# A change to a kernel

A Trainium2 kernel in raw Bass. Each change is traced through the code before it is run; then its result is given, and at the end why.

## The inputs

From the reference program:

~~~python
D_MODEL = 1024
BATCH = 1
SEQ = 512
DEPTH = 2
GRID_W = 64
CTX_LEN = 256
D_FF = 4 * D_MODEL
N_MOD = 6
MLA_HEADS = 8
QK_NOPE = 64
QK_ROPE = 32
QK_DIM = QK_NOPE + QK_ROPE
V_DIM = 64
MLA_WIDTH = MLA_HEADS * V_DIM
Q_LORA = 256
KV_LORA = 128
AXIS_DIM = QK_ROPE // 2
ROPE_THETA = 10000.0
Q_BLOCK = 128
SM_SCALE = 1.0 / math.sqrt(QK_DIM)
CONF_WIDTH = 256
CONF_K = 31
SC_WIDTH = 256
SC_K = 3
MIX_WIDTH = MLA_WIDTH + CONF_WIDTH + SC_WIDTH
Q_END = Q_LORA
KV_START = Q_END
KV_END = KV_START + KV_LORA
ROPE_END = KV_END + QK_ROPE
CONF_END = ROPE_END + 2 * CONF_WIDTH
IN_WIDTH = CONF_END + 3 * SC_WIDTH
EPS = 1e-6
DEPTH_2 = 1
HEAD_DIM = 64
ROPE_DIMS = HEAD_DIM // 4
ROPE_THETA_2 = 500000.0
NORM_EPS = 1e-6
NEG_INF = -1e30
NSA_HEADS = 8
NSA_KV_GROUPS = 2
NSA_Q_PER_KV = NSA_HEADS // NSA_KV_GROUPS
CMP_BLOCK = 32
CMP_STRIDE = 16
CMP_HIDDEN = 256
SLC_BLOCK = 64
SLC_TOPN = 16
FORCE_SCORE = 1e3
WIN = 512
NSA_QBLOCK = 64
DIL_PATTERNS = ((128, 1), (512, 4), (2048, 16))
def setup_inputs(seed=0):
    out = dict(first_inputs(seed))
    for name, value in second_inputs(seed + 1).items():
        if name != "x":
            out[name + "_2"] = value
    return out
def setup_inputs(seed=0):
    import zlib
    import numpy as np
    out = dict(_drawn_inputs(seed))
    spreads = {}
    factors = {'g_q': 4.124,
     'conf_dw_b': 3.534,
     'conf_ln_b': 4.733,
     'norm1_g_2': 4.546,
     'nsa_q_norm_2': 8.0,
     'nsa_k_norm_2': 8.0,
     'cmp_pe_k_2': 6.522,
     'dil_q_norm_2': 8.0,
     'dil_k_norm_2': 8.0,
     'cmp_pe_v_2': 6.922,
     'norm2_g_2': 8.0}
    for name, (base, spread) in spreads.items():
        noise = np.random.default_rng([zlib.crc32(name.encode()), seed]).standard_normal(out[name].shape)
        drawn = base * np.exp(spread * noise) if base else spread * noise
        out[name] = __import__('jax').numpy.asarray(drawn.astype(out[name].dtype))
    for name, factor in factors.items():
        out[name] = (out[name] * factor).astype(out[name].dtype)
    return out
~~~

## The kernel

This version passes the check below. Parts that the changes do not touch are left out, as marked.

~~~python
from contextlib import ExitStack
import numpy as np
import concourse.bass as bass
from concourse import mybir
ALU = mybir.AluOpType
ACT = mybir.ActivationFunctionType
AX = mybir.AxisListType
F32 = mybir.dt.float32
FR = mybir.dt.float32r
U32 = mybir.dt.uint32
EPS = 1e-6
NEG = -1e30
LAT = (0, 512)
MOMENTS = (0, 192, 512)
# ... lines 15 to 20 stand in the diff
C_N1, C_N2, C_QN, C_KN, C_DQ, C_DK = 0, 8, 16, 17, 20, 23
UW = 16 + 512 + 16 + 256 + 16
Z_KINDS = ["kv", "kr", "q0", "q1", "g0", "a0", "g1", "a1", "h0", "c0", "h1", "c1", "b0", "b1"]
Z2_KINDS = ["kvc0", "kvc1", "q0", "q1", "q2", "q3", "ks", "kw"]
NAT = [slice(128 * i, 128 * i + 128) for i in range(4)]
STRIDED = [slice(a, 512, 4) for a in range(4)]
PART_OF = {event: part for part, events in {
    "att_products": ("k_mm", "q_mm", "v_mm", "rot", "scores", "turned", "values", "pair", "turned_sums", "center"),
    "sparse_products": ("hid_mm", "hidt_mm", "kz_mm", "vcm_mm", "gate_mm", "bones", "rot2", "bs_mm", "bt_mm", "ns_mm", "nt_mm", "no_mm"),
# ... lines 30 to 36 stand in the diff
    "sparse_evicted": ("bs_exp", "ptc", "ns_exp", "ns_turned", "yn"),
    "dilated_evicted": ("mg", "ds_exp", "ds_turned", "yd"),
    "route_evicted": ("qp", "keys", "g_exp", "chosen", "g"),
    "mix_evicted": ("z_act", "m_hi", "y", "relu", "act_hi", "down0"),
    "peer_evicted": ("gelu", "w_hi", "pd0"),
# ... lines 42 to 48 stand in the diff
    "head_rows": ("rope_scaled", "rope_sin", "rope_cos", "rope_add", "blocks"),
    "sparse_rows": ("bs_masked", "bs_max", "bs_less", "bs_sum", "bs_recip", "bs_gate", "bs_gated", "bs_ready",
# ... lines 51 to 57 left out
class Signal:
    def __init__(self, sem, step):
        self.sem, self.step, self.value, self.at = sem, step, 0, {}
# ... lines 61 to 63 left out
class Engine:
    def __init__(self, k, e):
        self.k, self.e, self.seen, self.recent, self.split_to = k, e, {}, None, -1
    def wait_ge(self, name, key):
        if self.k.counting:
            return
        part = PART_OF.get(name, name)
        s = self.k.signals[part]
        value = s.at[name, key]
        if self.seen.get(part, 0) < value:
            self.seen[part] = value
            self.e.wait_ge(s.sem, value)
    def done(self, name, key, step=1):
        part = PART_OF.get(name, name)
        s = self.k.signals.get(part)
        if s is None:
            s = self.k.signals[part] = Signal(self.k.nc.alloc_semaphore(f"s_{part}"), step)
        s.value += step
        assert self.k.counting or s.at[name, key] == s.value, (name, key)
        s.at[name, key] = s.value
        if step == 1:
            self.recent = (name, key)
        return s.sem, step
# ... lines 87 to 94 left out
class Ring:
    def __init__(self, bufs):
        self.bufs, self.at = bufs, {}
        self.begin()
    def begin(self):
        self.free, self.held = [(i, ()) for i in range(len(self.bufs))], {}
    def take(self, eng, key, *ends):
        i, before = self.free.pop(0)
        for end in before:
            eng.wait_ge(*end)
        self.at[key] = self.bufs[i]
        if ends:
            self.free.append((i, ends))
        else:
            self.held[key] = i
        return self.bufs[i]
    def give(self, key, *ends):
        self.free.append((self.held.pop(key), ends))
    def of(self, key):
        return self.at.get(key, self.bufs[0])
class Linear:
    def __init__(self, name, nslab, K, ncol, segs, hh, hl, ready, ends, side=1, order=None):
        self.name, self.nslab, self.K, self.ncol, self.hh, self.hl = name, nslab, K, ncol, hh, hl
        self.segs = segs if callable(segs) else lambda c: segs
        self.ready, self.ends, self.side, self.order = ready, ends, side, order or list(range(K))
# ... lines 120 to 132 left out
class Room:
    def __init__(self, nc, at):
        self.nc, self.at = nc, at
    def tensor(self, name, shape, dt=F32):
# ... lines 137 to 139 left out
        t = self.nc.alloc_sbuf_tensor_at(name, shape, dt, offset=self.at)
        self.at += (size + 31) // 32 * 32
        return t
def memory(k, nc, io):
# ... lines 144 to 151 stand in the diff
    k.WKV = nc.alloc_sbuf_tensor_at("WKV", [128, 1024], F32, offset=base.at)
    k.td = [new(f"TD{i}", [128, 768]) for i in range(2)]
    k.rs = [new(f"RS{i}", [128, 768]) for i in range(2)]
    k.epsc = new("epsc", [128, 1])
    k.ident = new("ident", [128, 128])
    k.ones = new("ones", [128, 128])
# ... lines 158 to 162 left out
    k.cols = [new(f"cols{i}", [128, 165]) for i in range(2)]
    k.MODs = [new(f"MODs{i}", [128, 48, 2]) for i in range(2)]
    k.mrow = [new(f"mrow{i}", [128, 256]) for i in range(2)]
    k.csil = new("csil", [128, 48])
    k.AB = new("AB", [128, 6, 8, 2])
# ... lines 168 to 176 left out
    k.U = new("U", [128, 2, UW])
    k.CH = new("CH", [128, 2, UW])
    k.g2 = [new(f"G2{i}", [128, 768]) for i in range(2)]
    k.AHm = nc.alloc_sbuf_tensor_at("AHm", [128, 4, 768], FR, offset=r.at)
    k.ALm = nc.alloc_sbuf_tensor_at("ALm", [128, 4, 768], FR, offset=r.at + 12288)
# ... lines 182 to 189 stand in the diff
    k.V = new("V", [128, 6, 512])
    k.qr = [new(f"QR{i}", [96, 768]) for i in range(2)]
# ... lines 192 to 280 left out
def plan_slabs(k, io):
    plan = []
    mods = [[("mod", l, s) for s in range(25)] for l in range(2)]
    k.mods = {}
    def put(name, i, src):
        plan.append((name, i, True, src))
    def mod(m):
        if m[2] < 24:
            plan.append((m[0:2], m[2], False, io["w_mod"][m[1], m[2]]))
    def woven(name, n, src, rest, each):
        for i in range(n):
            put(name, i, src(i))
            now = [rest.pop(0) for _ in range(min(each(i), len(rest)))]
# ... lines 294 to 301 stand in the diff
        woven(("w_o", l), 4, lambda s: io["w_o"][l, s], rest, lambda s: 1)
        rest = mods[1] if l == 0 else []
        for g in range(8):
            woven(("up", l, g), 2, lambda s: io["w1"][l, 2 * g + s], rest, lambda s: min(g, 1))
            woven(("down", l, g), 2, lambda s: io["w2"][l, 2 * g + s], rest, lambda s: min(g, 1))
    def plain(name, n, src):
# ... lines 308 to 331 left out
    k.slab_of = {(name, i): n for n, (name, i, _, _) in enumerate(plan)}
    k.split_at = [n for n, p in enumerate(plan) if p[2]]
    k.ordinal = {n: i for i, n in enumerate(k.split_at)}
    k.slab_end = {}
def both(l):
    return [LAT, CTX] if l == 0 else [LAT]
def which(s0):
    return 0 if s0 < 512 else 1
def landed_slab(n):
# ... lines 341 to 371 stand in the diff
    if n >= len(k.plan) or not k.plan[n][2] or n <= act.split_to or n in quarters_of(k):
        return
# ... lines 374 to 381 stand in the diff
        return
# ... lines 383 to 399 stand in the diff
        p = k.psum.take(pe, ("mod", l, s))
        w = place_of(k, n)[:, :].rearrange("p (k n) -> p k n", k=8)
        pe.wait_ge("csil", 0)
        pe.wait_ge(*landed_slab(n))
        for kk in range(8):
            q = 32 * (kk % 4)
            mm = pe.e.matmul(p[q:q + 32, 0:256], k.csil[:, 2 * kk:2 * kk + 32], w[:, kk, :], start=(kk < 4), stop=(kk >= 4),
                             tile_position=(0, q))
        mm.then_inc(*pe.done("mod_mm", (l, s)))
    for q in mod_closes(l, s):
        tensor_mod_close(k, pe, l, q)
def tensor_mod_close(k, pe, l, s):
# ... lines 412 to 418 stand in the diff
    if s == 24:
        return
# ... lines 421 to 432 stand in the diff
        vector_mod_close(k, dve, l, q)
def vector_mod_close(k, dve, l, s):
    p, o = k.psum.of(("mod", l, s)), B_MOD + 2 * s
    dve.wait_ge("mod_col", (l, s))
    m = k.MODs[l][:, 2 * s:2 * s + 2, :]
    dve.e.tensor_reduce(m, p[:, 512:768].rearrange("p (c g r) -> p c r g", c=2, g=4)[:, :, 0:2, :], AX.X,
                        ALU.add).then_inc(*dve.done("mod_sum", (l, s)))
    dve.wait_ge("mod_sum", (l, s))
    dve.e.tensor_tensor(
        m, m, k.cols[l][:, o:o + 2].rearrange("p (c v) -> p c v", v=1).broadcast_to([128, 2, 2]),
        ALU.add).then_inc(*dve.done("mod_set", (l, s)))
def vector_scales(k, dve, l, dst, m, g, plus):
    dve.wait_ge("mod_set", (l, 4 * m + 3))
    for v in range(2):
        dve.e.scalar_tensor_tensor(k.AB[:, dst, :, v], k.MODs[l][:, 8 * m:8 * m + 8, v], plus, k.cols[l][:, g:g + 8],
                                   ALU.add, ALU.mult).then_inc(*dve.done("scale", (l, dst, v)))
def vector_scale_squares(k, dve, l, d):
# ... lines 450 to 456 stand in the diff
        out = {}
# ... lines 458 to 464 stand in the diff
                n = k.slab_of[L.name, c // L.per]
                wh, wl = split_views(k, n, L.K)
                if c not in out:
                    out[c] = ring.take(pe, (L.name, c), *L.ends(c))
                if n not in quarters_of(k):
                    pe.wait_ge("slab_lo", n)
                k.slab_end[n] = (L.name, c)
                cs = slice(128 * (c % L.per), 128 * (c % L.per) + 128)
                for kk in part:
                    first, last = kk == L.order[0], kk == L.order[-1]
                    if n in quarters_of(k):
                        q = 4 * kk // L.K
                        pe.wait_ge("slab_lo", (n, q) if q < 3 else n)
                    pe.wait_ge(*L.ready(kk))
                    for (s0, sn) in L.segs(c):
                        o, z = out[c][:, s0:s0 + sn], slice(s0, s0 + sn)
                        pe.e.matmul(o, wh[:, kk, cs], L.hh[:, kk, z], start=first, stop=False)
                        pe.e.matmul(o, wh[:, kk, cs], L.hl[:, kk, z], start=False, stop=False)
                        mm = pe.e.matmul(o, wl[:, kk, cs], L.hh[:, kk, z], start=False, stop=last)
                if kk == L.order[-1]:
                    mm.then_inc(*pe.done("chunk", (L.name, c)))
        for c in g:
            yield c
        while mods:
            tensor_mod(k, pe, *mods.pop(0)[1:])
def scalar_linear(k, act, L):
    for begun, g in L.groups():
        mods = [m for s in begun for m in k.mods[L.name, s]] + (mods if not begun else [])
        for s in begun:
            scalar_split(k, act, k.slab_of[L.name, s])
# ... lines 495 to 502 left out
def vector_linear(k, dve, L):
    for begun, g in L.groups():
        mods = [m for s in begun for m in k.mods[L.name, s]] + (mods if not begun else [])
# ... lines 506 to 515 left out
def scalar_square(k, act, name, c, src, a, b, squares=None):
    t = (squares or k.TA).take(act, (name, c), ("stat", (name, c)))
    act.e.activation(t[:, a:b], src[:, a:b], ACT.Square).then_inc(*act.done("square", (name, c)))
def scalar_square_summed(k, act, name, c, src, a, b):
    t = k.TA.take(act, (name, c), ("sq_sum", (name, c + 1)) if c < 6 else ("stat", (name, c)))
    act.e.activation(t[:, a:b], src[:, a:b], ACT.Square).then_inc(*act.done("square", (name, c)))
def vector_square_sum(k, dve, name, c, a, b):
    t, before = k.TA.of((name, c)), k.TA.of((name, c - 1))
    dve.wait_ge("square", (name, c))
    if c > 1:
        dve.wait_ge("sq_sum", (name, c - 1))
    dve.e.tensor_tensor(t[:, a:b], t[:, a:b], before[:, a:b], ALU.add).then_inc(*dve.done("sq_sum", (name, c)))
def tensor_stat_sum(k, pe, name, segs, ring=None):
    ring = ring or k.psum
    p = ring.take(pe, ("stat", name), ("rstd_ln", name))
    for c in (6, 7):
        t = k.TA.of((name, c))
        pe.wait_ge(*(("sq_sum", (name, 6)) if c == 6 else ("square", (name, 7))))
        for (s0, sn) in segs:
            mm = pe.e.matmul(p[:, s0:s0 + sn], k.ones[:, :], t[:, s0:s0 + sn], start=(c == 6), stop=(c == 7))
        mm.then_inc(*pe.done("stat", (name, c)))
def tensor_stat(k, pe, name, c, n, segs, ring=None, squares=None, keep=False):
    ring, squares = ring or k.psum, squares or k.TA
    if c == 0:
        ring.take(pe, ("stat", name))
    p, t = ring.of(("stat", name)), squares.of((name, c))
    pe.wait_ge("square", (name, c))
    for (s0, sn) in segs:
        mm = pe.e.matmul(p[:, s0:s0 + sn], k.ones[:, :], t[:, s0:s0 + sn], start=(c == 0), stop=(c == n - 1))
    mm.then_inc(*pe.done("stat", (name, c)))
    if c == n - 1 and not keep:
        ring.give(("stat", name), ("rstd_ln", name))
def scalar_rstd(k, act, name, n, D, segs, ring, *ends):
    scalar_rstd_log(k, act, name, n, D, segs, ring, *ends)
    scalar_rstd_root(k, act, name, segs)
def scalar_rstd_log(k, act, name, n, D, segs, ring, *ends):
    a, b = span(segs)
    p = ring.of(("stat", name))
    r = k.RS.take(act, name, *ends)
    act.wait_ge("stat", (name, n - 1))
    act.e.activation(r[:, a:b], p[:, a:b], ACT.Ln, bias=k.epsc[:, 0:1], scale=1.0 / D).then_inc(*act.done("rstd_ln", name))
def scalar_rstd_root(k, act, name, segs):
    a, b = span(segs)
# ... lines 559 to 566 stand in the diff
            act.wait_ge("norm_t", (name, c, s0))
            for end in free:
                act.wait_ge(*end)
            if shift:
                act.e.activation(hh[:, c, z], t[:, z], ACT.Identity, bias=shift(c, s0)).then_inc(
# ... lines 572 to 578 stand in the diff
            z = slice(s0, s0 + sn)
            b = shift(c, s0) if shift else 0.0
            dve.wait_ge("norm_hi", (name, c, s0))
            for end in free:
                dve.wait_ge(*end)
            i = dve.e.scalar_tensor_tensor(hl[:, c, z], t[:, z], b, hh[:, c, z].bitcast(F32), ALU.add, ALU.subtract)
# ... lines 585 to 597 stand in the diff
    return "norm_t", (name, n - 1, segs[-1][0])
def scalar_y_squares(k, act, y, d, c, segs):
    a, b = span(segs)
    act.wait_ge("scale", (y[1], d, 1))
    over = ("sq_sum", (y, c + 1)) if c < 6 and d == 1 else ("moments", (y, c))
    t = k.TA.take(act, ("yy", y, c), over)
    act.e.activation(t[:, a:b], k.Y[:, c, a:b], ACT.Square).then_inc(*act.done("square", ("yy", y, c)))
    if c < 7 and d == 1:
        t = k.RS.take(act, ("gy", y, c), over)
        for (s0, sn) in segs:
            z, v = slice(s0, s0 + sn), which(s0)
            i = act.e.activation(t[:, z], k.Y[:, c, z], ACT.Square, scale=k.AB[:, d, c, v:v + 1])
        i.then_inc(*act.done("square", ("gy", y, c)))
def vector_xy(k, dve, y, d, c, segs):
    dve.wait_ge("scale", (y[1], d, 1))
    t = k.TD.take(dve, ("xy", y, c), ("sq_sum", (y, c + 1)) if c < 6 else ("moments", (y, c)))
    for (s0, sn) in segs:
# ... lines 615 to 619 left out
    i.then_inc(*dve.done("xy", (y, c)))
def vector_sums(k, dve, y, c, a, b, all_three):
    sums = (("xy", k.TD), ("yy", k.TA), ("gy", k.RS))
    dve.wait_ge("xy", (y, c))
    if all_three:
        dve.wait_ge("square", ("yy", y, c))
        dve.wait_ge("square", ("gy", y, c))
    if c > 1:
        dve.wait_ge("sq_sum", (y, c - 1))
    for kind, ring in sums if all_three else sums[0:1]:
        t, before = ring.of((kind, y, c)), ring.of((kind, y, c - 1))
        i = dve.e.tensor_tensor(t[:, a:b], t[:, a:b], before[:, a:b], ALU.add)
    i.then_inc(*dve.done("sq_sum", (y, c)))
def tensor_moments(k, pe, y, d, l, segs):
    p = k.psum.take(pe, ("moments", y), ("summed", y))
    pe.wait_ge("scale_sq", (l, d))
    for c in (6, 7):
        if c == 6:
            pe.wait_ge("sq_sum", (y, 6))
        for m, o in enumerate(MOMENTS):
            if c == 7:
                pe.wait_ge(*(("xy", (y, 7)) if m == 2 else ("square", ("yy", y, 7))))
            src = k.TD.of(("xy", y, c)) if m == 2 else k.RS.of(("gy", y, 6)) if m == 1 and c == 6 else k.TA.of(("yy", y, c))
            for (s0, sn) in segs:
                v, n, z = which(s0), sn // 4, o + s0 // 4
                w = k.AB[:, (4 + d // 2, d)[m - 1], 7, v:v + 1].broadcast_to([128, 32]) if c == 7 and m > 0 else k.ones[:, 0:32]
                for q in range(4):
                    mm = pe.e.matmul(p[32 * q:32 * q + 32, z:z + n], w, src[:, s0 + n * q:s0 + n * q + n],
                                     start=(c == 6 and m != 1 and s0 == 0), stop=(c == 7 and m > 0 and s0 == segs[-1][0]),
                                     tile_position=(0, 32 * q))
        mm.then_inc(*pe.done("moments", (y, c)))
def tensor_moment(k, pe, y, l, c, segs):
    p = k.psum.of(("moments", y))
    pe.wait_ge("scale_sq", (l, 3))
    pe.wait_ge("square", ("yy", y, c))
    for m, o in enumerate(MOMENTS if c > 5 else MOMENTS[0:2]):
        if m == 2:
            pe.wait_ge(*(("sq_sum", (y, 6)) if c == 6 else ("xy", (y, 7))))
        src = (k.TD.of(("xy", y, c)) if m == 2 else k.TA.of(("yy", y, c)))
        for (s0, sn) in segs:
# ... lines 660 to 667 left out
def tensor_rows(k, pe, names, i, segs):
    p, t = k.psum.take(pe, ("rows", names[i]), ("rstd", names[i])), k.TA.of(("roots", names[0]))
    pe.wait_ge(("inverse1", "inverse2")[i], names[0])
    n, o = sum(sn for _, sn in segs) // 4, 192 * (1 - i)
    for q in range(4):
        mm = pe.e.matmul(p[:, 256 * q:256 * q + n], k.ident[:, 32 * q:32 * q + 1].broadcast_to([128, 128]), t[:, o:o + n],
                         start=True, stop=True)
    mm.then_inc(*pe.done("rows_mm", names[i]))
def scalar_roots(k, act, names, segs, slab, ss):
# ... lines 677 to 684 left out
    act.e.activation(t[:, 576:576 + n], ss[:, 0:n], ACT.Sqrt, bias=k.epsc[:, 0:1],
                     scale=1.0 / 1024).then_inc(*act.done("root2", y))
    for name in names:
        r = k.RS.take(act, name, norm_end(name, 8, segs))
        act.wait_ge("rows_mm", name)
        rows = k.psum.of(("rows", name))[:, :].rearrange("p (q n) -> p q n", q=4)
        for (s0, sn) in segs:
            i = act.e.activation(r[:, s0:s0 + sn].rearrange("p (q n) -> p q n", q=4), rows[:, :, s0 // 4:(s0 + sn) // 4], ACT.Copy)
        i.then_inc(*act.done("rstd", name))
def vector_roots(k, dve, names, segs, xx, ss):
# ... lines 695 to 701 left out
    dve.wait_ge("inverse1", y)
    dve.e.tensor_tensor(u, r, p[:, MOMENTS[1]:MOMENTS[1] + n], ALU.mult).then_inc(*dve.done("gains", (y, 0)))
    dve.wait_ge("gains", (y, 0))
    dve.e.scalar_tensor_tensor(u, p[:, MOMENTS[2]:MOMENTS[2] + n], 2.0, u, ALU.mult, ALU.add).then_inc(*dve.done("gains", (y, 1)))
# ... lines 706 to 708 left out
    dve.e.tensor_tensor(ss[:, 0:n], u, xx[:, 0:n], ALU.add).then_inc(*dve.done("summed", y))
    dve.wait_ge("root2", y)
    dve.e.reciprocal(t[:, 0:n], t[:, 576:576 + n]).then_inc(*dve.done("inverse2", y))
def vector_add_norm_split(k, dve, names, slab, segs, gain, scale, shift, hh, hl, *free):
# ... lines 713 to 715 left out
    def low(c):
        u = k.TD.of((x, c))
        for (s0, sn) in segs:
            z = slice(s0, s0 + sn)
            dve.wait_ge("norm_hi", (x, c, s0))
            for end in free:
                dve.wait_ge(*end)
            i = dve.e.scalar_tensor_tensor(hl[:, c, z], u[:, z], shift(c, s0) if shift else 0.0, hh[:, c, z].bitcast(F32),
                                           ALU.add, ALU.subtract)
        i.then_inc(*dve.done("norm_lo", (x, c)))
    def scaled(c):
        t = k.TD.take(dve, (y, c), ("x_new", (y, c)))
        dve.wait_ge("rstd", y)
        for (s0, sn) in segs:
# ... lines 730 to 732 left out
    def added(c):
        dve.wait_ge("norm_t", (y, c, segs[-1][0]))
        dve.e.tensor_tensor(k.X[:, c, a:b], k.X[:, c, a:b], k.TD.of((y, c))[:, a:b], ALU.add).then_inc(
# ... lines 736 to 739 left out
    for c in range(8):
        u = k.TD.take(dve, (x, c), ("norm_lo", (x, c)))
        dve.wait_ge("rstd", x)
        dve.wait_ge("x_new", (y, c))
        for (s0, sn) in segs:
            z = slice(s0, s0 + sn)
            dve.e.scalar_tensor_tensor(u[:, z], k.X[:, c, z], scale(c, s0), rx[:, z], ALU.mult, ALU.mult).then_inc(
# ... lines 747 to 752 left out
def vector_norm_in_place(k, dve, name, src, segs, gain, key):
    a, b = span(segs)
    r = k.RS.of(name)
    dve.wait_ge("rstd", name)
# ... lines 757 to 759 left out
def sync_start(k, sp, io):
    sp.e.dma_start(k.X[:, :, 0:512], io["xT"]).then_inc(*sp.landed("x_lat"))
    sp.e.dma_start(k.X[:, :, 512:768], io["ctxT"]).then_inc(*sp.landed("x_ctx"))
def pool_start(k, pool, io):
    pool.e.dma_start(k.ident[:, :], io["ident"]).then_inc(*pool.landed("ident"))
    pool.e.dma_start(k.ones[:, :], io["ones"]).then_inc(*pool.landed("ones"))
    for i in range(2):
        pool.e.dma_start(k.cols[i][:, :], io["cols"][i]).then_inc(*pool.landed(f"cols{i}"))
# ... lines 768 to 772 left out
def vector_start(k, dve):
    dve.e.memset(k.epsc[:, :], EPS).then_inc(*dve.done("eps", 0))
    dve.e.memset(k.csil[:, :], 0.0).then_inc(*dve.done("csil_zeroed", 0))
    dve.wait_ge("eps", 0)
    for name in ("cols0", "cols1", "cols2", "cosM", "sinM", "x_lat", "x_ctx"):
# ... lines 778 to 788 stand in the diff
    act.wait_ge("cols1", 0)
# ... lines 790 to 823 stand in the diff
    return lambda c, s0: k.MODs[l][:, 8 * m + c, which(s0):which(s0) + 1]
def padded(buf, c, s0, sn):
# ... lines 826 to 829 left out
def z_linear(k, l):
    return Linear(("w_in", l), 7, 8, 256, lambda c: [LAT, CTX] if c < 2 else both(l), k.HH, k.HL,
# ... lines 832 to 838 stand in the diff
                tensor_stat(k, pe, ("qn", l), j, 2, segs, None, k.ZS)
# ... lines 840 to 844 left out
def scalar_z(k, act, l):
# ... lines 846 to 853 stand in the diff
        kind, p = Z_KINDS[c], k.psum.of((L.name, c))
        if kind[0] in "ac":
# ... lines 856 to 858 left out
        act.wait_ge("chunk", (L.name, c))
# ... lines 860 to 880 left out
        if kind == "g1":
            rows = [(("kvn", l), 128, [LAT, CTX], ("kv_normed", l)), (("qn", l), 256, both(l), ("q_normed", l))]
            for name, D, segs, end in rows:
                scalar_rstd_log(k, act, name, 1 if D == 128 else 2, D, segs, k.psum, end)
            for name, D, segs, end in rows:
                scalar_rstd_root(k, act, name, segs)
# ... lines 887 to 900 stand in the diff
    L = z_linear(k, l)
    for c in vector_linear(k, dve, L):
        kind, p = Z_KINDS[c], k.psum.of((L.name, c))
        if (l, c) == (1, 0):
            for i in range(4):
                vector_split_quarter(k, dve, k.slab_of[L.name, 2], i)
# ... lines 907 to 909 left out
        dve.wait_ge("chunk", (L.name, c))
        dve.wait_ge("z_act", (l, Z_KINDS[c - 1]))
        dve.wait_ge("zeroed", (l, 1))
        for (s0, sn) in L.segs(c):
# ... lines 914 to 942 left out
    scored, turned, outs, pairs, head, done = [], [], [], [], [], 0
# ... lines 944 to 997 left out
def tensor_att(k, pe, l):
    segs = both(l)
    if l == 0:
        tensor_mod_close(k, pe, 0, 21)
    for kind, u in att_order(l):
# ... lines 1003 to 1027 left out
        elif kind == "values":
# ... lines 1029 to 1034 left out
            for b in range(nb):
                for half in range(2):
                    t = nb * half + b
                    mm = pe.e.matmul(o[64 * half:64 * half + 64, q0:q0 + 128], k.V[:, k0 // 128 + t, 64 * h:64 * h + 64],
                                     ptb[:, 128 * t:128 * t + 128], start=(b == 0), stop=(b == nb - 1),
                                     tile_position=(0, 64 * half))
# ... lines 1041 to 1043 left out
        elif kind == "pair":
# ... lines 1045 to 1047 left out
            for (s0, sn) in segs:
                for half in range(2):
                    mm = pe.e.matmul(p[64 * half:64 * half + 64, s0:s0 + sn], k.fold[:, :],
                                     k.OT.of((l, 2 * u + half))[:, s0:s0 + sn], start=True, stop=True,
                                     tile_position=(0, 64 * half))
# ... lines 1053 to 1055 left out
            for q in range(nq):
                for half in range(2):
                    n = nq * (2 * u + half) + q
                    mm = pe.e.matmul(p[64 * half:64 * half + 64, 128 * q:128 * q + 128],
                                     k.MX[:, 1, n:n + 1].broadcast_to([128, 64]), k.ident[:, :], start=True, stop=True,
                                     tile_position=(0, 64 * half))
# ... lines 1062 to 1082 left out
    segs = both(l)
# ... lines 1084 to 1087 left out
        for (s0, sn) in (LAT, CTX):
# ... lines 1089 to 1094 left out
        for (s0, sn) in segs:
# ... lines 1096 to 1104 left out
def scalar_att(k, act, l):
    segs = both(l)
    a, b = span(segs)
    act.wait_ge(*z_linear(k, l).end)
    for kind, u in att_order(l):
# ... lines 1110 to 1112 left out
        elif kind == "head":
            h, part = u
# ... lines 1115 to 1121 left out
            elif part == 1:
                qb = k.QR.take(act, (l, h), end)
                act.wait_ge("q_mm", (l, h))
                act.e.activation(qb[:, a:b], k.psum.of(("qh", l, h))[0:96, a:b], ACT.Copy,
                                 scale=SM).then_inc(*act.done("q_head", (l, h)))
# ... lines 1127 to 1168 left out
    segs = both(l)
# ... lines 1170 to 1272 left out
    return k.slab_of[name, max(i for n, i in k.slab_of if n == name)] + 2
def tensor_mix(k, pe, l):
    segs = both(l)
# ... lines 1276 to 1294 left out
    segs = both(l)
# ... lines 1296 to 1298 left out
        for (s0, sn) in segs:
# ... lines 1300 to 1305 left out
    L = o_linear(k, l)
# ... lines 1307 to 1324 left out
        U = up_linear(k, l, g)
# ... lines 1326 to 1351 left out
    segs = both(l)
# ... lines 1353 to 1356 left out
        dve.e.tensor_copy(k.ACC[:, 0:192], k.td[1][:, 256:448]).then_inc(*dve.done("xx_kept", 1))
    for c in range(4, 8):
        for (s0, sn) in segs:
# ... lines 1360 to 1369 left out
    L = o_linear(k, l)
# ... lines 1371 to 1382 left out
        U = up_linear(k, l, g)
# ... lines 1384 to 1508 left out
        for kk in range(8):
# ... lines 1510 to 1539 left out
    L = z2_linear(k)
# ... lines 1541 to 1551 left out
        p, rows = k.psn.take(pe, "gates", ("gate", 0)), k.GIT
# ... lines 1553 to 1558 left out
    L = z2_linear(k)
# ... lines 1560 to 1599 left out
    L = z2_linear(k)
# ... lines 1601 to 1649 left out
    elif i in (5, 6):
# ... lines 1651 to 1672 left out
    elif i in (4, 5, 6):
# ... lines 1674 to 1689 left out
    elif i in (5, 6):
# ... lines 1691 to 1745 left out
        L = dqk_linear(k, hp)
# ... lines 1747 to 1963 left out
    L = mg_linear(k)
# ... lines 1965 to 2131 left out
    def low(c):
        dve.wait_ge("um_hi", c)
        dve.e.scalar_tensor_tensor(k.HL2[:, c, :], k.UP[:, c, :], 0.5, k.HH2[:, c, :].bitcast(F32), ALU.mult,
                                   ALU.subtract).then_inc(*dve.done("um_lo", c))
# ... lines 2136 to 2168 left out
    L = q_linear(k)
# ... lines 2170 to 2402 left out
def sync_early(k, sp, io):
    route = route_order()
    base = k.slab_of[("u", 0), 0]
# ... lines 2406 to 2461 left out
        L = p_linear(k, g)
# ... lines 2463 to 2475 left out
        L = p_linear(k, g)
# ... lines 2477 to 2515 left out
def sync_late(k, sp, io):
    for n in range(k.slab_of[("u", NPRE - 1), 0] + 5, len(k.plan)):
        sync_send(k, sp, n)
    for c in range(8):
        if c >= 4:
            sp.wait_ge(f"out{c % 4}", c - 4)
        sp.wait_ge("x_out", c)
        sp.e.dma_start(io["out"][:, c, :], k.X[:, c, 0:512]).then_inc(*sp.landed(f"out{c % 4}", c))
    for c in range(4, 8):
        sp.wait_ge(f"out{c % 4}", c)
# ... lines 2526 to 2564 left out
def pool_program(k, pool, io):
# ... lines 2566 to 2572 left out
    pool_queries(k, pool, io)
    pool_early(k, pool, io)
# ... lines 2575 to 2581 stand in the diff
    sync_early(k, sp, io)
    sync_late(k, sp, io)
def rings(k):
    k.rings = []
    def ring(bufs):
        k.rings.append(Ring(bufs))
        return k.rings[-1]
    k.psum = ring(k.ps)
    k.psw, k.psn = ring(k.ps[0:2]), ring([p[:, z:z + 512] for p in k.ps[2:4] for z in (0, 512)])
    k.TA, k.TD, k.RS = ring(k.ta), ring(k.td), ring(k.rs)
# ... lines 2592 to 2599 left out
def build(nc, io):
# ... lines 2601 to 2605 left out
    for k.counting in (True, False):
        for ring in k.rings:
# ... lines 2608 to 2611 left out
        pe, act, dve, pool, sp = engines = [Engine(k, e) for e in queues]
# ... lines 2613 to 2674 left out
def lay_out(a):
# ... lines 2676 to 2682 left out
    cols = []
# ... lines 2684 to 2686 left out
        cols.append(np.concatenate([columns(a[n][l]) for n in ("g_pre_mix", "g_post_mix", "g_pre_mlp", "g_post_mlp", "g_q", "g_kv",
                                                              "conf_dw_b", "conf_ln_g", "conf_ln_b", "g_branch")]
                                   + [cw, sw, columns(a["b_mod"][l])], 1))
# ... lines 2690 to 2699 left out
    order = (ch(256) + list(range(320, 416)) + list(range(320, 352)) + ch(0) + ch(128)
# ... lines 2701 to 2710 left out
    order = half(512) + half(640) + half(576) + half(704)
# ... lines 2712 to 2767 left out
~~~

## The check

Each version is built for the chip and then run in the instruction-level simulator with its race detector on. The run must end, and the outputs must be finite and agree with the reference within bounds. A version can fail by a data race, a semaphore race, a deadlock, NaN or inf, wrong values, a read of memory that it has not written, or a refusal by the build. The simulator fills memory that was never written with NaN and refuses most reads of bytes that still belong to an earlier tile.

## Change 1, to the kernel above

~~~diff
--- before.py
+++ after.py
@@ -15,6 +15,7 @@
 CTX = (512, 256)
 SLAB = 2048
 NPRE = 22
+FIRST = (0, 4, 1, 5, 2, 6, 3, 7)
 SM = 1.0 / float(np.sqrt(np.float64(96)))
 G_PRE, G_POST, G_PRE2, G_POST2, G_Q, G_KV, DW_B, LN_G, LN_B, G_BR, CW, SW, B_MOD = (
     0, 8, 16, 24, 32, 34, 35, 37, 39, 41, 49, 111, 117)
@@ -30,7 +31,7 @@
     "dilated_products": ("ds_mm", "dt_mm", "do_mm"),
     "route_products": ("keys_mm", "chosen_mm", "g_mm"),
     "mod_products": ("mod_mm", "mod_col"),
-    "rms_rows": ("square", "rstd_ln", "xx", "rstd", "root1", "root2"),
+    "rms_rows": ("square", "rstd_ln", "xx", "roots", "rstd", "root1", "root2"),
     "sums": ("moments", "rows_mm"),
     "att_evicted": ("k_head", "q_head", "v", "p_exp", "p_turned", "o_out", "sum_rows", "silu"),
     "heads_evicted": ("kvc", "rope_raw", "rope_sq", "rope_ln", "rope_rstd", "vsw", "gate_rows", "gate", "dv", "hid_rows", "hid", "kz", "vcm"),
@@ -42,7 +43,7 @@
     "merge_evicted": ("y_hi", "um_hi"),
     "zeros": ("eps", "csil_zeroed", "fold", "zeroed", "kv_zeroed", "pc_zeroed", "kd_zeroed"),
     "scaled": ("scale", "scale_sq", "gains", "cols_scaled", "mod_sum", "mod_set"),
-    "normed": ("norm_t", "norm_lo", "x_new", "sq_sum", "xy", "inverse1", "inverse2", "summed", "xx_kept", "kv_normed", "q_normed", "branch"),
+    "normed": ("x_sq", "norm_t", "norm_lo", "x_new", "sq_sum", "xy", "inverse1", "inverse2", "summed", "xx_kept", "kv_normed", "q_normed", "branch"),
     "convolved": ("tap", "conv", "centered", "conf_normed"),
     "att_rows": ("row_max", "recip", "o_scaled", "rope_s", "rope_c", "roped", "kr_copy"),
     "mix_rows": ("z_dve", "m_lo", "relu_sq", "act_lo", "down"),
@@ -144,8 +145,10 @@
     base = Room(nc, (nc.sbuf_base + 63) // 64 * 64)
     new = base.tensor
     k.X = new("X", [128, 8, 768])
+    y_at = base.at
     k.Y = new("Y", [128, 8, 768])
     k.stage = [new(f"stage{i}", [128, SLAB]) for i in range(2)]
+    at = base.at
     k.WH = [new(f"WH{i}", [128, SLAB], FR) for i in range(2)]
     k.WL = [new(f"WL{i}", [128, SLAB], FR) for i in range(2)]
     k.ta = [new(f"TA{i}", [128, 768]) for i in range(2)]
@@ -182,8 +185,8 @@
     h = Room(nc, z.at)
     k.HH = h.tensor("HH", [128, 8, 768], FR)
     k.HL = h.tensor("HL", [128, 8, 768], FR)
-    k.first = k.stage + [nc.alloc_sbuf_tensor_at(f"first{n}", [128, SLAB], F32, offset=z.at + 8192 * (n - 2))
-                         for n in range(2, 8)]
+    homes = [at + 8192, at + 24576] + [y_at + 8192 * i for i in range(3)] + [r.at + 8192 * i for i in range(3)]
+    k.first = [nc.alloc_sbuf_tensor_at(f"first{n}", [128, SLAB], F32, offset=o) for n, o in enumerate(homes)]
     new = Room(nc, z.at).tensor
     k.WQ = new("WQ", [128, 2, 768])
     k.tda = [new(f"TDa{i}", [96, 512]) for i in range(2)]
@@ -294,8 +297,8 @@
             k.mods[name, i] = now
             for m in now:
                 mod(m)
-    for m in mods[0][0:8]:
-        mod(m)
+    for s in FIRST:
+        mod(mods[0][s])
     for l in range(2):
         rest = mods[0][8:] if l == 0 else []
         woven(("w_in", l), 7, lambda s: io["w_in"][l, s], rest, lambda s: 2)
@@ -341,31 +344,31 @@
     return f"first{n}" if n < 8 else f"slab{n % 2}", n
 def place_of(k, n):
     return k.first[n] if n < 8 else k.stage[n % 2]
+def buffer_free(k, o):
+    return ("chunk", k.slab_end[k.split_at[o - 2]]) if o >= 2 else ("mod_mm", (0, FIRST[1]))
 def sync_send(k, sp, n):
     if n >= len(k.plan):
         return
     name, i, split, src = k.plan[n]
-    if n in (8, 9):
-        sp.wait_ge("mod_mm", (0, n - 8))
-    elif n >= 10:
+    if n >= 10:
         if k.plan[n - 2][2]:
             sp.wait_ge("slab_lo", n - 2)
         else:
             sp.wait_ge("mod_mm", k.plan[n - 2][0][1:] + (k.plan[n - 2][1],))
     sp.e.dma_start(place_of(k, n)[:, 0:src.shape[-1]], src).then_inc(*sp.landed(*landed_slab(n)))
 def quarters_of(k):
-    return [k.slab_of[name] for name in ((("down", 0, 0), 0), (("down", 1, 0), 0), (("w_in", 1), 2), ("win2", 2))]
+    return [k.slab_of[name] for name in ((("w_in", 0), 0), (("down", 0, 0), 0), (("down", 1, 0), 0), (("w_in", 1), 2), ("win2", 2))]
 def scalar_split_quarter(k, act, n, i):
     act.split_to = n
     o, z = k.ordinal[n], slice(512 * i, 512 * i + 512)
     act.wait_ge(*landed_slab(n))
-    act.wait_ge("chunk", k.slab_end[k.split_at[o - 2]])
+    act.wait_ge(*buffer_free(k, o))
     act.e.activation(k.WH[o % 2][:, z], k.stage[n % 2][:, z], ACT.Copy).then_inc(*act.done("slab_hi", (n, i)))
 def vector_split_quarter(k, dve, n, i):
     dve.split_to = n
     o, z = k.ordinal[n], slice(512 * i, 512 * i + 512)
     dve.wait_ge("slab_hi", (n, i))
-    dve.wait_ge("chunk", k.slab_end[k.split_at[o - 2]])
+    dve.wait_ge(*buffer_free(k, o))
     dve.e.tensor_tensor(k.WL[o % 2][:, z], k.stage[n % 2][:, z], k.WH[o % 2][:, z].bitcast(F32),
                         ALU.subtract).then_inc(*dve.done("slab_lo", n if i == 3 else (n, i)))
 def scalar_split(k, act, n):
@@ -374,8 +377,7 @@
     act.split_to = n
     w, o = k.plan[n][3].shape[-1], k.ordinal[n]
     act.wait_ge(*landed_slab(n))
-    if o >= 2:
-        act.wait_ge("chunk", k.slab_end[k.split_at[o - 2]])
+    act.wait_ge(*buffer_free(k, o))
     act.e.activation(k.WH[o % 2][:, 0:w], k.stage[n % 2][:, 0:w], ACT.Copy).then_inc(*act.done("slab_hi", n))
 def vector_split(k, dve, n):
     if n >= len(k.plan) or not k.plan[n][2] or n <= dve.split_to or n in quarters_of(k):
@@ -383,17 +385,16 @@
     dve.split_to = n
     w, o = k.plan[n][3].shape[-1], k.ordinal[n]
     dve.wait_ge("slab_hi", n)
-    if o >= 2:
-        dve.wait_ge("chunk", k.slab_end[k.split_at[o - 2]])
+    dve.wait_ge(*buffer_free(k, o))
     dve.e.tensor_tensor(k.WL[o % 2][:, 0:w], k.stage[n % 2][:, 0:w], k.WH[o % 2][:, 0:w].bitcast(F32),
                         ALU.subtract).then_inc(*dve.done("slab_lo", n))
 def split_views(k, n, K):
     i, w = k.ordinal[n] % 2, k.plan[n][3].shape[-1]
     return (k.WH[i][:, 0:w].rearrange("p (k n) -> p k n", k=K), k.WL[i][:, 0:w].rearrange("p (k n) -> p k n", k=K))
 def mod_closes(l, s):
-    if s == 0 or (l, s) in ((0, 8), (0, 22)):
-        return []
-    return [6, 7] if (l, s) == (0, 7) else [s - 1]
+    return [] if s == 0 or (l, s) == (0, 22) or (l == 0 and s <= 8) else [s - 1]
+def mod_turn(l, s):
+    return FIRST.index(s) if l == 0 and s < 8 else s
 def tensor_mod(k, pe, l, s):
     if s < 24:
         n = k.slab_of[("mod", l), s]
@@ -412,7 +413,7 @@
     p = k.psum.of(("mod", l, s))
     pe.wait_ge("mod_row", (l, s))
     for j in range(2):
-        mm = pe.e.transpose(p[:, 512 + 128 * j:640 + 128 * j], k.mrow[s % 2][:, 128 * j:128 * j + 128], k.ident[:, :])
+        mm = pe.e.transpose(p[:, 512 + 128 * j:640 + 128 * j], k.mrow[mod_turn(l, s) % 2][:, 128 * j:128 * j + 128], k.ident[:, :])
     mm.then_inc(*pe.done("mod_col", (l, s)))
     k.psum.give(("mod", l, s), ("mod_set", (l, s)))
 def scalar_mod(k, act, l, s):
@@ -421,12 +422,12 @@
     scalar_split(k, act, k.slab_of[("mod", l), s] + 1)
     p = k.psum.of(("mod", l, s))
     act.wait_ge("mod_mm", (l, s))
-    if (l, s) >= (0, 2):
-        act.wait_ge("mod_col", (l, s - 2) if s >= 2 else (l - 1, s + 22))
-    act.e.activation(k.mrow[s % 2][:, :], p[:, 0:256], ACT.Copy).then_inc(*act.done("mod_row", (l, s)))
+    i = mod_turn(l, s)
+    if (l, i) >= (0, 2):
+        before = (l, i - 2) if i >= 2 else (l - 1, i + 22)
+        act.wait_ge("mod_col", (0, FIRST[before[1]]) if before < (0, 8) else before)
+    act.e.activation(k.mrow[mod_turn(l, s) % 2][:, :], p[:, 0:256], ACT.Copy).then_inc(*act.done("mod_row", (l, s)))
 def vector_mod(k, dve, l, s):
-    if (l, s) == (0, 6):
-        vector_split(k, dve, 8)
     if s < 24:
         vector_split(k, dve, k.slab_of[("mod", l), s] + 1)
     for q in mod_closes(l, s):
@@ -450,7 +451,7 @@
     dve.wait_ge("scale", (l, d, 1))
     dve.e.tensor_tensor(k.AB[:, 4 + d // 2, :, :], k.AB[:, d, :, :], k.AB[:, d, :, :], ALU.mult).then_inc(
         *dve.done("scale_sq", (l, d)))
-def tensor_linear(k, pe, L, ring=None):
+def tensor_linear(k, pe, L, ring=None, between=None):
     ring = ring or k.psum
     for begun, g in L.groups():
         mods = [m for s in begun for m in k.mods[L.name, s]] + (mods if not begun else [])
@@ -458,7 +459,9 @@
         each = len(g) > 1 and (L.K == 8 or len(g) == 4)
         parts = [L.order] if len(g) == 1 else [[kk] for kk in L.order] if each else [L.order[:-1], L.order[-1:]]
         for part in parts:
-            if len(g) == 2 and len(part) == 1 and part[0] == L.order[L.K // 2]:
+            if between and g[0] == 0:
+                between(k, pe, part[0])
+            if len(g) == 2 and len(part) == 1 and part[0] == L.order[6 if between else L.K // 2]:
                 while mods:
                     tensor_mod(k, pe, *mods.pop(0)[1:])
             for c in g:
@@ -559,8 +562,10 @@
     r = k.RS.of(name)
     act.wait_ge("rstd_ln", name)
     act.e.activation(r[:, a:b], r[:, a:b], ACT.Exp, scale=-0.5).then_inc(*act.done("rstd", name))
-def scalar_norm_split(k, act, name, n, segs, shift, hh, *free):
+def scalar_norm_split(k, act, name, n, segs, shift, hh, *free, between=None):
     for c in range(n):
+        if between:
+            between(k, act, c)
         for (s0, sn) in segs:
             z = slice(s0, s0 + sn)
             t = k.TD.of((name, c))
@@ -572,7 +577,7 @@
                     *act.done("norm_hi", (name, c, s0)))
             else:
                 act.e.activation(hh[:, c, z], t[:, z], ACT.Copy).then_inc(*act.done("norm_hi", (name, c, s0)))
-def vector_norm_split(k, dve, name, src, segs, scale, shift, hh, hl, *free):
+def vector_norm_split(k, dve, name, src, segs, scale, shift, hh, hl, *free, between=None):
     def low(c):
         t = k.TD.of((name, c))
         for (s0, sn) in segs:
@@ -585,13 +590,17 @@
         i.then_inc(*dve.done("norm_lo", (name, c)))
     r = k.RS.of(name)
     for c, s in enumerate(src):
+        early = between and c > 0 and c % 2 == 0
+        if early:
+            low(c - 1)
+            between(k, dve, c)
         t = k.TD.take(dve, (name, c), ("norm_lo", (name, c)))
         dve.wait_ge("rstd", name)
         for (s0, sn) in segs:
             z = slice(s0, s0 + sn)
             dve.e.scalar_tensor_tensor(t[:, z], s[:, z], scale(c, s0), r[:, z], ALU.mult, ALU.mult).then_inc(
                 *dve.done("norm_t", (name, c, s0)))
-        if c > 0:
+        if c > 0 and not early:
             low(c - 1)
     low(len(src) - 1)
 def norm_end(name, n, segs):
@@ -778,11 +787,27 @@
         dve.wait_ge(name, 0)
     dve.wait_ge("ident", 0)
     dve.e.tensor_tensor(k.fold[:, :], k.ident[:, 0:64], k.ident[:, 64:128], ALU.add).then_inc(*dve.done("fold", 0))
-    for t in (k.U, k.CH):
-        op = dve.e.memset(t[:, :, :], 0.0)
-    op.then_inc(*dve.done("zeroed", (0, 1)))
-    for s in range(8):
-        vector_mod(k, dve, 0, s)
+    for c in range(1, 8, 2):
+        t = k.TD.take(dve, ("x_sq", c), ("stat", (("x", 0), c)))
+        dve.e.tensor_tensor(t[:, :], k.X[:, c, :], k.X[:, c, :], ALU.mult).then_inc(*dve.done("x_sq", c))
+    vector_first_pair(k, dve, 0)
+    for i in range(2):
+        vector_split_quarter(k, dve, 8, i)
+def vector_first_pair(k, dve, j):
+    z = slice(2 * j, 2 * j + 2)
+    for s in (j, 4 + j):
+        vector_mod_close(k, dve, 0, s)
+    dve.wait_ge("mod_set", (0, 4 + j))
+    for v in range(2):
+        op = dve.e.scalar_tensor_tensor(k.AB[:, 0, z, v], k.MODs[0][:, 8 + 2 * j:10 + 2 * j, v], 1.0,
+                                        k.cols[0][:, G_PRE + 2 * j:G_PRE + 2 * j + 2], ALU.add, ALU.mult)
+    op.then_inc(*dve.done("scale", (0, 0, j)))
+def vector_first(k, dve, c):
+    if c == 2:
+        for i in (2, 3):
+            vector_split_quarter(k, dve, 8, i)
+    vector_first_pair(k, dve, c // 2)
+    dve.wait_ge("scale", (0, 0, c // 2))
 def scalar_start(k, act):
     act.wait_ge("eps", 0)
     act.wait_ge("cols0", 0)
@@ -790,34 +815,70 @@
     act.wait_ge("cT", 0)
     act.wait_ge("csil_zeroed", 0)
     act.e.activation(k.csil[:, 0:16], k.cT[:, :, :].rearrange("p k v -> p (k v)"), ACT.Silu).then_inc(*act.done("csil", 0))
+    act.e.preload_act_table_set("natural_log")
     act.wait_ge("x_lat", 0)
     act.wait_ge("x_ctx", 0)
-    for c in range(8):
+    for c in range(0, 8, 2):
         scalar_square(k, act, ("x", 0), c, k.X[:, c, :], 0, 768)
-        if c % 2 == 1:
-            scalar_mod(k, act, 0, c // 2)
-    scalar_rstd(k, act, ("x", 0), 8, 1024, [LAT, CTX], k.psum, norm_end(("x", 0), 8, [LAT, CTX]))
+    p = k.psum.of(("stat", ("x", 0)))
+    t, r = k.RS.take(act, "xx", ("xx_kept", 0)), k.RS.take(act, ("x", 0), norm_end(("x", 0), 8, [LAT, CTX]))
+    act.wait_ge("stat", (("x", 0), 7))
+    act.e.activation(t[:, 192:384], p[:, 0:192], ACT.Ln, bias=k.epsc[:, 0:1], scale=1.0 / 1024).then_inc(
+        *act.done("rstd_ln", ("x", 0)))
+    act.wait_ge("rstd_ln", ("x", 0))
+    act.e.activation(t[:, 192:384], t[:, 192:384], ACT.Exp, scale=-0.5).then_inc(*act.done("roots", 0))
+    scalar_mod(k, act, 0, 0)
     scalar_mod(k, act, 0, 4)
-    r, p = k.RS.take(act, "xx", ("xx_kept", 0)), k.psum.of(("stat", ("x", 0)))
+    act.wait_ge("rows_mm", ("x", 0))
+    rows = k.psum.of(("rows", ("x", 0)))[:, :].rearrange("p (q n) -> p q n", q=4)
     for (s0, sn) in (LAT, CTX):
-        for q in range(4):
-            z, n = slice(32 * q, 32 * q + 32), sn // 4
-            i = act.e.activation(r[z, s0 // 4:s0 // 4 + n], p[z, s0 + n * q:s0 + n * q + n], ACT.Copy)
-    i.then_inc(*act.done("xx", 0))
-    scalar_mod(k, act, 0, 5)
-    scalar_split(k, act, 8)
-    for s in (6, 7):
+        i = act.e.activation(r[:, s0:s0 + sn].rearrange("p (q n) -> p q n", q=4), rows[:, :, s0 // 4:(s0 + sn) // 4], ACT.Copy)
+    i.then_inc(*act.done("rstd", ("x", 0)))
+    for i in range(2):
+        scalar_split_quarter(k, act, 8, i)
+    act.e.activation(t[:, 0:192], p[:, 0:192], ACT.Copy).then_inc(*act.done("xx", 0))
+def scalar_first(k, act, c):
+    if c == 2:
+        for i in (2, 3):
+            scalar_split_quarter(k, act, 8, i)
+    for s in ((), (1,), (5, 2), (6,), (3,), (7,), (), ())[c]:
         scalar_mod(k, act, 0, s)
+    act.wait_ge("mod_set", (0, c // 2))
 def tensor_start(k, pe):
+    name = ("x", 0)
     pe.wait_ge("ident", 0)
     pe.wait_ge("ones", 0)
+    p = k.psum.take(pe, ("stat", name))
     for c in range(8):
-        tensor_stat(k, pe, ("x", 0), c, 8, [LAT, CTX], keep=True)
-        if c % 2 == 1:
-            tensor_mod(k, pe, 0, c // 2)
-    for s in range(4, 8):
+        t = k.TD.of(("x_sq", c)) if c % 2 else k.TA.of((name, c))
+        pe.wait_ge(*(("x_sq", c) if c % 2 else ("square", (name, c))))
+        for (s0, sn) in (LAT, CTX):
+            n, z = sn // 4, s0 // 4
+            for q in range(4):
+                mm = pe.e.matmul(p[32 * q:32 * q + 32, z:z + n], k.ones[:, 0:32], t[:, s0 + n * q:s0 + n * q + n],
+                                 start=(c == 0 and s0 == 0), stop=(c == 7 and s0 > 0), tile_position=(0, 32 * q))
+        mm.then_inc(*pe.done("stat", (name, c)))
+    for s in (0, 4):
         tensor_mod(k, pe, 0, s)
-    k.psum.give(("stat", ("x", 0)), ("xx", 0))
+    for s in (0, 4):
+        tensor_mod_close(k, pe, 0, s)
+    k.psum.give(("stat", name), ("xx", 0))
+    p = k.psum.take(pe, ("rows", name), ("rstd", name))
+    pe.wait_ge("roots", 0)
+    for q in range(4):
+        mm = pe.e.matmul(p[:, 256 * q:256 * q + 192], k.ident[:, 32 * q:32 * q + 1].broadcast_to([128, 128]),
+                         k.RS.of("xx")[:, 192:384], start=True, stop=True)
+    mm.then_inc(*pe.done("rows_mm", name))
+    tensor_mod(k, pe, 0, 1)
+    tensor_mod_close(k, pe, 0, 1)
+    tensor_mod(k, pe, 0, 5)
+def tensor_first(k, pe, kk):
+    closed = {1: 5, 2: 2, 3: 6, 4: 3, 5: 7}
+    begun = {1: 2, 2: 6, 3: 3, 4: 7}
+    if kk in closed:
+        tensor_mod_close(k, pe, 0, closed[kk])
+    if kk in begun:
+        tensor_mod(k, pe, 0, begun[kk])
 def gain_of(k, d):
     return lambda c, s0: k.AB[:, d, c, which(s0):which(s0) + 1]
 def shift_of(k, l, m):
@@ -832,7 +893,7 @@
                   lambda kk: ("norm_lo", (("x", l), kk)), lambda c: [z_event(l, Z_KINDS[c])], 4 if l else 2)
 def tensor_z(k, pe, l):
     segs = both(l)
-    for c in tensor_linear(k, pe, z_linear(k, l)):
+    for c in tensor_linear(k, pe, z_linear(k, l), None, None if l else tensor_first):
         if c == 6:
             tensor_stat(k, pe, ("kvn", l), 0, 1, [LAT, CTX], None, k.ZS)
             for j in range(2):
@@ -846,8 +907,7 @@
     if l == 1:
         act.wait_end("layer0", "pe")
     else:
-        act.wait_ge("mod_set", (0, 7))
-        scalar_norm_split(k, act, ("x", 0), 8, [LAT, CTX], shift_of(k, 0, 0), k.HH)
+        scalar_norm_split(k, act, ("x", 0), 8, [LAT, CTX], shift_of(k, 0, 0), k.HH, between=scalar_first)
     L = z_linear(k, l)
     for c in scalar_linear(k, act, L):
         a, b = span(L.segs(c))
@@ -887,14 +947,13 @@
 def vector_z(k, dve, l):
     if l == 1:
         dve.wait_end("layer0", "pe", "act")
-        dve.e.memset(k.U[:, :, :], 0.0).then_inc(*dve.done("zeroed", (l, 0)))
-        dve.e.memset(k.CH[:, :, :], 0.0).then_inc(*dve.done("zeroed", (l, 1)))
+    else:
+        dve.wait_ge("scale", (0, 0, 0))
+        vector_norm_split(k, dve, ("x", 0), [k.X[:, c, :] for c in range(8)], [LAT, CTX], gain_of(k, 0), shift_of(k, 0, 0),
+                          k.HH, k.HL, between=vector_first)
+    for i, t in enumerate((k.U, k.CH)):
+        dve.e.memset(t[:, :, :], 0.0).then_inc(*dve.done("zeroed", (l, i)))
     if l == 0:
-        vector_scales(k, dve, 0, 0, 1, G_PRE, 1.0)
-        dve.wait_ge("scale", (0, 0, 1))
-        dve.wait_ge("mod_set", (0, 7))
-        vector_norm_split(k, dve, ("x", 0), [k.X[:, c, :] for c in range(8)], [LAT, CTX], gain_of(k, 0), shift_of(k, 0, 0),
-                          k.HH, k.HL)
         dve.wait_ge("xx", 0)
         dve.wait_ge("norm_lo", (("x", 0), 7))
         dve.e.tensor_copy(k.td[1][:, 256:448], k.RS.of("xx")[:, 0:192]).then_inc(*dve.done("xx_kept", 0))
@@ -2575,7 +2634,7 @@
     pool_late(k, pool, io)
 def sync_program(k, sp, io):
     sync_start(k, sp, io)
-    for n in (0, 1, 2, 3, 4, 5, 8, 6, 7):
+    for n in (0, 1, 8, 2, 3, 4, 5, 6, 7):
         sync_send(k, sp, n)
     for n in range(9, k.slab_of[("u", 0), 0] + 3):
         sync_send(k, sp, n)
~~~

### Trace

1. The diff in order.
 - `FIRST` is added. `roots` joins `rms_rows` and `x_sq` joins `normed`.
 - `k.first` moves: slabs 0 and 1 go to WH1 and WL1 (`at + 8192`, `at + 24576`), 2–4 to Y, 5–7 to `r.at`.
 - Layer 0's first eight mod slabs are sent in the order 0, 4, 1, 5, 2, 6, 3, 7.
 - `buffer_free` replaces the `o >= 2` guards, `sync_send` loses its wait for n = 8, 9, and slab 8 is split in quarters.
 - `mod_closes` returns nothing for l = 0, s <= 8. `mrow` is indexed by `mod_turn`.
 - `tensor_linear` gains `between`, and its mods move from kk = 4 to kk = 6. Both norm splits gain `between`.
 - The start functions are rewritten: squares are shared by ScalarE and VectorE, stats go to four column groups, rows are broadcast by matmul. `*_first` functions weave mods 1–3 and 5–7 into the first norm and linear.
 - The memsets of U and CH move behind the norm. The send order becomes 0, 1, 8, 2, ….

2. New homes. WH0, WH1, WL0, WL1 take 8192 bytes each, so `at + 8192` is WH1 and `at + 24576` is WL1. Y holds 8·768·4 = 24576 bytes, exactly three slabs. AHm and ALm at `r.at` also total 24576. Could ordinal 1 overwrite slab 0 or 1 early? `buffer_free` returns `("mod_mm", (0, FIRST[1]))`, which is mod 4, issued on TensorE after mod 0; matmuls complete in program order, as the Trainium skill's TensorE page states. That closes it. What else sits at `r.at` at that moment is in omitted lines.

3. Stage reuse. Slab 8 goes to stage0 and 9 to stage1, neither used by `first` now. Slab 10 waits `slab_lo` 8, which `n if i == 3` registers. Closed.

4. `mrow` reuse. Turns are s0→0, s4→1, s1→2, s5→3, s2→4. For s = 1, i = 2 and before = (0, 0), so the wait is `mod_col` (0, 0), and mrow[0] was used by s0. For s = 8, before = (0, 6), so the wait is for FIRST[6] = 3. Correct.

5. Scale pairs. Mod s fills MODs columns 2s and 2s+1. Pair j reads 8+2j and 9+2j, filled by mod 4+j, after `dve.wait_ge("mod_set", (0, 4 + j))`. ScalarE waits `mod_set` (0, c//2) for the shift. Right for j = 0, 1, 2 and 3.

6. Stat sums. `start=(c == 0 and s0 == 0)` opens the bank once per quadrant. The context columns 128–191 find cleared bits and overwrite, per the Trainium skill's PSUM page. Each q is a different quadrant, so no group clears another.

7. PSUM slots of `k.psum`. `rows` views a buffer as four runs of 256 columns, and `psn` splits a buffer at 0 and 512, so a buffer is 1024 fp32 columns = 4 KiB = two banks. PSUM has 16 KiB per partition, so at most four buffers exist, called 0–3. `take` does `self.free.pop(0)`, strictly first in, first out. A take with ends is appended back at once, carrying those ends. By hand:
 - stat→0, mod 0→1, mod 4→2; free [3].
 - closes of 0 and 4, then `give` of stat: free [3, 1, 2, 0(xx)].
 - rows→3 with its end: free [1, 2, 0(xx), 3(rstd)].
 - mod 1→1, closed; mod 5→2, held: free [0(xx), 3(rstd), 1(mod_set 1)].

8. The linear's first group. The new hooks assume chunks 0 and 1 advance kk by kk (side 2 for layer 0; `groups()` is left out, but `between` with `part[0]` from 0 to 7 needs this form). At kk = 0, `out[c] = ring.take(pe, (L.name, c), *L.ends(c))` gives chunk 0 slot 0 and chunk 1 slot 3, each with `z_event` as its end. Free: [1(mod_set 1), 0(z of chunk 0), 3(z of chunk 1)].

9. kk = 1: `tensor_mod_close(…, 5)` gives slot 2, so free is [1, 0z, 3z, 2(mod_set 5)]. Then mod 2 takes slot 1 after mod_set (0, 1). Is that met? VectorE's `vector_first(2)` closes mod 1 after quarters 2 and 3, whose `slab_hi` ScalarE issues first at its c = 2. `mod_row` 5 comes from the same ScalarE step, after mod_mm 5. `norm_lo` 1 comes from the early `low(c - 1)`. All of kk = 1 can proceed. Free: [0z, 3z, 2].

10. kk = 2: close of mod 2 gives slot 1, so free is [0z, 3z, 2(mod_set 5), 1(mod_set 2)]. Then `begun[2]` = 6 calls `tensor_mod(k, pe, 0, 6)`, which runs `p = k.psum.take(pe, ("mod", l, s))`. The pop yields slot 0 with the end `z_event` of chunk 0, although slot 2 stands free further down.

11. Can that wait pass? Chunk 0's `z_event` is the end of its eviction, and the evicting engines wait `("chunk", (L.name, c))`. That is incremented only at `kk == L.order[-1]`, which is kk = 7, on the same TensorE queue behind this wait. TensorE at kk = 2 therefore waits for its own kk = 7. Could the wait be skipped as already seen? `seen` skips only values already waited for, and this event lies later than anything TensorE waited on. The value exists from the counting pass, so a real wait is emitted.

12. Was the old code clear of this? It ran mods 0–7 before the chunks. With free [3, 1, 2, 0] the chunks took 3 and 1, mods 8 and 9 at kk = 4 took 2 and 0, and only these two takes fell inside the group. Now mods 2, 6, 3, 7, 8 and 9 all take slots inside the group while only one non-chunk entry precedes the chunk entries. The count disagrees by design of the queue, not by timing.

13. Other engines then stall: ScalarE at mod_mm 6 in `scalar_first(3)`, VectorE at norm_hi 3. Nothing releases TensorE.

14. Weighing. The moved buffers, quarters and mrow turns close on printed lines, apart from the contents of `r.at`. The fault in steps 10–11 is met on every schedule, in the first linear, before any output. The forecast is a hang: TensorE waits on the eviction of a chunk it has not finished.

Verdict before the run: it deadlocks (chance of passing: 6 in 100).

### Result

The version deadlocked.

~~~text
DeadlockException: Deadlock detected!
simulate(): machine quiescent with 17 timeline(s) still parked — deadlock:
  core 0 I-20009: parked on SemWait { wait: SyncWait { sync_type: semaphore, id: 101, ant_name: Some("s_mod_products"), wait_mode: sem_ge_imm, wait_value: Some(11), wait_reg: None }, receive_overhead_ns: 8 }
  core 0 I-23508: parked on SemWait { wait: SyncWait { sync_type: semaphore, id: 112, ant_name: Some("s_norm_hi"), wait_mode: sem_ge_imm, wait_value: Some(7), wait_reg: None }, receive_overhead_ns: 7 }
[cut]
~~~

## Trying a fix

Steps 10 and 11 found it. `s_mod_products` 11 is `mod_mm` of mod 6, which ScalarE awaits. `s_norm_hi` 7 is channel 3, behind `scalar_first(3)`. The printed output is cut. Chunks 0 and 1 must leave the free list until the mods before kk = 6 have taken slots.

~~~diff
--- before.py
+++ after.py
@@ -463,4 +463,7 @@
                 between(k, pe, part[0])
             if len(g) == 2 and len(part) == 1 and part[0] == L.order[6 if between else L.K // 2]:
+                if between and g[0] == 0:
+                    for c in g:
+                        ring.give((L.name, c), *L.ends(c))
                 while mods:
                     tensor_mod(k, pe, *mods.pop(0)[1:])
@@ -469,5 +472,5 @@
                 wh, wl = split_views(k, n, L.K)
                 if c not in out:
-                    out[c] = ring.take(pe, (L.name, c), *L.ends(c))
+                    out[c] = ring.take(pe, (L.name, c), *(() if between and g[0] == 0 else L.ends(c)))
                 if n not in quarters_of(k):
                     pe.wait_ge("slab_lo", n)
~~~

Mods 2, 6, 3 and 7 alternate on slots 1 and 2, each waiting for a `mod_set` that VectorE can reach. At kk = 6 the chunk slots queue behind both, so mods 8 and 9 take 1 and 2, and later takes meet the ends in the old order. The risks are the left-out contents at `r.at`, slot numbers that differ from the old ones, and a fault the hang hid. A pass is more likely than not. Chance of passing: 77 in 100.

The patched version passed the check.

The pass confirms that holding the two chunk slots back removes the wait. For the contents at `r.at` it shows only that the simulator found no fault. Neither hunk was run alone, and the patched version was not run on a chip. The patch cures the fault and keeps mods 2, 6, 3 and 7 inside the first group, as the change set out to do. It still depends on a count: two entries stand ahead of the chunk slots when mods 8 and 9 take theirs. That the later takes keep the old order rests partly on left-out lines.

## Why change 1 failed

The rule comes from `Ring.take`: a take with ends puts the buffer back on the list at once, so a later take on the same queue may wait for an end that this queue has yet to make possible. Before the change only mods 8 and 9 took slots inside the group, and two other entries stood ahead of the chunks'. A chip would hang too: the wait is an emitted semaphore wait, and the Trainium skill's hang page lists unsatisfiable waits as a cause. Not run on a chip.

The trace in hindsight. The verdict before the run was right. Steps 10 and 11 decided it, and both hold. Step 8 rested on the left-out `groups()`, step 11 on the left-out body of `z_event`, and step 7 on the left-out allocation for taking four buffers where its arithmetic gave at most four; the parked waits agree with all three. Step 2's open doubt about what else sits at `r.at` is not settled by the deadlock; the patched version, which keeps those homes, passed the simulator.

To carry over. When a change takes buffers from a first-in, first-out ring in the middle of a producer's loop, replay the free list by hand and check that no take pops an entry whose release needs a later instruction of the same queue.
